# A change to a kernel

A Trainium2 kernel in Tile. Each change is traced through the code before it is run; then its result is given, and at the end why.

## The inputs

From the reference program:

~~~python
D_MODEL = 1024
BATCH = 1
SEQ = 1024
DEPTH = 2
A_HEAD_DIM = 64
A_Q_HEADS = 8
A_KV_HEADS = 2
WINDOW = 128
ROPE_THETA = 10000.0
B_HEADS = 4
B_HEAD_DIM = 128
B_CONV = 4
B_CHUNK = 64
LRU_WIDTH = D_MODEL
LRU_BLOCKS = 4
LRU_CONV = 4
LRU_C = 8.0
D_FF = 4 * D_MODEL
A_Q_W = A_Q_HEADS * A_HEAD_DIM
A_KV_W = A_KV_HEADS * A_HEAD_DIM
B_W = B_HEADS * B_HEAD_DIM
HYB_SPLITS = (A_Q_W, A_KV_W, A_KV_W, 3 * B_W, B_W, B_HEADS, B_HEADS)
HYB_PROJ = A_Q_W + 2 * A_KV_W + 4 * B_W + 2 * B_HEADS
MIX_W = A_Q_W + B_W
N_HYB = (DEPTH + 1) // 2
N_REC = DEPTH // 2
DN_ALPHA = (2 * DEPTH) ** 0.25
DN_BETA = (8 * DEPTH) ** -0.25
LN_EPS = 1e-5
NORM_EPS = 1e-6
kernel_name = 'hybrid_swa_deltanet_rglru_deepnorm_trunk'
~~~

The reference program's inputs, by name, type and shape:

~~~text
x: float32 [1, 1024, 1024]
hyb_w_in: float32 [1, 1024, 2824]
hyb_sinks: float32 [1, 8]
hyb_conv_w: float32 [1, 4, 1536]
hyb_a_log: float32 [1, 4]
hyb_dt_bias: float32 [1, 4]
hyb_norm_w: float32 [1, 128]
hyb_w_out: float32 [1, 1024, 1024]
rec_w_in: float32 [1, 1024, 2048]
rec_conv_w: float32 [1, 4, 1024]
rec_conv_b: float32 [1, 1024]
rec_w_a: float32 [1, 4, 256, 256]
rec_b_a: float32 [1, 1024]
rec_w_x: float32 [1, 4, 256, 256]
rec_b_x: float32 [1, 1024]
rec_lambda: float32 [1, 1024]
rec_w_out: float32 [1, 1024, 1024]
ln1_g: float32 [2, 1024]
ln1_b: float32 [2, 1024]
mlp_w1: float32 [2, 1024, 4096]
mlp_w2: float32 [2, 4096, 1024]
ln2_g: float32 [2, 1024]
ln2_b: float32 [2, 1024]
~~~

## The kernel

This version passes the check below. Parts that the changes do not touch are left out, as marked.

~~~python
from contextlib import ExitStack
import numpy as np
import concourse.bass as bass
from concourse import mybir
from concourse._compat import with_exitstack
F32 = mybir.dt.float32
F32R = mybir.dt.float32r
I32 = mybir.dt.int32
AF = mybir.ActivationFunctionType
ALU = mybir.AluOpType
AX = mybir.AxisListType
PSUM = bass.MemoryType.PSUM
P = 128
D = 1024
T = 1024
CH = 512
# ... lines 17 to 35 stand in the diff
    V, G, S, PE = nc.vector, nc.gpsimd, nc.scalar, nc.tensor
    cpool = ctx.enter_context(tc.tile_pool(name="cpool", bufs=1))
    gpool = ctx.enter_context(tc.tile_pool(name="gpool", bufs=14))
    wpool = ctx.enter_context(tc.tile_pool(name="wpool", bufs=2))
    tpool = ctx.enter_context(tc.tile_pool(name="tpool", bufs=14))
    pmm = ctx.enter_context(tc.tile_pool(name="pmm", bufs=4, space=PSUM))
    pmx = ctx.enter_context(tc.tile_pool(name="pmx", bufs=4, space=PSUM))
    dpool = ctx.enter_context(tc.tile_pool(name="dpool", bufs=1, space=bass.MemoryType.DRAM))
    uid = [0]
    def nm(s):
        uid[0] += 1
        return f"{s}_{uid[0]}"
    def gran(dt=F32):
# ... lines 49 to 54 stand in the diff
        return pmm.tile([P, 512], F32, tag="mm", name=nm("mm"))
    def mx_ps():
        return pmx.tile([P, 512], F32, tag="mx", name=nm("mx"))
    def v4(a):
        return a.rearrange("p (a b) -> p a b", a=4)
    def bc_last(a, n):
# ... lines 61 to 78 stand in the diff
    nsink, nexpa, rcs, rcn, hba, hbx = (kc[:, a:a + n] for a, n in
                                         ((0, 8), (8, 4), (12, 8), (20, 8), (28, 8), (36, 8)))
    V.tensor_scalar(nsink, W["sinks"], -1.0, None, ALU.mult)
    S.activation(nexpa, W["alog"], AF.Exp)
    V.tensor_scalar(nexpa, nexpa, -1.0, None, ALU.mult)
    V.tensor_scalar(hba, W["rba"], 0.5, None, ALU.mult)
    V.tensor_scalar(hbx, W["rbx"], 0.5, None, ALU.mult)
    scp = {}
    def softplus(o, x, n):
        t = cpool.tile([P, 6, 16], F32, name=nm("spt"), tag="spt")[:, :, :n]
        ab, e, d, z, z2, p = (t[:, i, :] for i in range(6))
        V.scalar_tensor_tensor(ab, x, -1.0, x, ALU.mult, ALU.max)
        S.activation(e, ab, AF.Exp, scale=-1.0)
        V.tensor_scalar(d, e, 2.0, None, ALU.add)
# ... lines 93 to 96 left out
        for k in (15, 13, 11, 9, 7, 5, 3):
            V.scalar_tensor_tensor(p, p, 1.0 / k, z2, ALU.add, ALU.mult)
        V.scalar_tensor_tensor(p, p, 1.0, z, ALU.add, ALU.mult)
        V.tensor_scalar(ab, x, 0.0, None, ALU.max)
        V.scalar_tensor_tensor(o, p, 2.0, ab, ALU.mult, ALU.add)
    def rsqrt(w, x, t, scale=1.0):
        V.tensor_scalar(w.bitcast(I32), x.bitcast(I32), -0.5, RSQRT_MAGIC, ALU.mult, ALU.add)
        c = 1.0
        for _ in range(3):
# ... lines 106 to 110 left out
            V.scalar_tensor_tensor(w, t, 3.0 * c * c, w, ALU.subtract, ALU.mult)
            c = -2.0 * c * c * c
        V.tensor_scalar(w, w, scale / c, None, ALU.mult)
    nlam = kc[:, 44:52]
    V.tensor_scalar(nlam, W["lam"], -1.0, None, ALU.mult)
    softplus(rcs, nlam, 8)
    V.tensor_scalar(rcn, rcs, 4.0, None, ALU.mult)
    V.tensor_scalar(rcs, rcs, -4.0, None, ALU.mult)
    wcount = [0]
    def wblock(src, n=1024):
        st = wpool.tile([P, 1024], F32, tag="ws", name=nm("ws"), bufs=3)[:, :n]
        nc.sync.dma_start(st, src)
# ... lines 123 to 128 stand in the diff
            S.copy(h, st)
        if wcount[0] % 4 == 0:
            G.tensor_tensor(l, st, h, ALU.subtract)
# ... lines 132 to 160 stand in the diff
                              I["xT"][:, 2 * k2:2 * k2 + 2, c * CH:(c + 1) * CH])
            for j in range(2):
# ... lines 163 to 178 stand in the diff
                for t in range(NT):
# ... lines 180 to 186 stand in the diff
        nc.scalar.dma_start(t[:, :1024], I["ln"][2 * which:2 * which + 1, :].to_broadcast([P, 1024]))
        nc.scalar.dma_start(t[:, 1024:], I["ln"][2 * which + 1:2 * which + 2, :].to_broadcast([P, 1024]))
        return t
    def layernorm(v, g, yT, n):
        st = cpool.tile([P, 24], F32, tag="lns", name=nm("lns"), bufs=4)
# ... lines 192 to 194 left out
        V.tensor_scalar(st[:, 14:15], st[:, 13:14], LN_EPS, None, ALU.add)
        rsqrt(st[:, 15:16], st[:, 14:15], st[:, 16:17])
        V.scalar_tensor_tensor(v, v, st[:, 12:13], g[:, :1024], ALU.subtract, ALU.mult)
        V.scalar_tensor_tensor(v, v, st[:, 15:16], g[:, 1024:], ALU.mult, ALU.add)
        if yT is not None:
            for q in range(2):
                ps = mx_ps()
                for k in range(4):
                    f = (4 * q + k) * P
                    PE.transpose(ps[:, k * P:(k + 1) * P], v[:, f:f + P], ident)
                h, l = yT.quad(q, n)
                split_ps(h, l, v4(ps))
    def ytile(yg, n):
        return yg[n // 2][:, (n % 2) * 1024:(n % 2 + 1) * 1024]
    def mlp(layer, c, yT, yg):
        w1, w2 = I[f"w1_{layer}"], I[f"w2_{layer}"]
        for e in range(8):
# ... lines 212 to 221 stand in the diff
                sh.append(h)
                sl.append(l)
                yield
            for half in range(2):
                ps = [mm_ps() for _ in range(NT)]
                for p in range(2):
                    wh, wl = wblock(w2[(e * 2 + half) * 2 + p])
                    for j in range(2):
                        f = 2 * p + j
                        for n in range(NT):
                            a, b = n * P, (n + 1) * P
                            mm3(ps[n], sh[f][:, a:b], sl[f][:, a:b], wh[:, j * 512:(j + 1) * 512],
                                wl[:, j * 512:(j + 1) * 512], f == 0, f == 3)
                    if p == 1:
                        for n in range(NT):
                            y = ytile(yg, n)[:, half * 512:(half + 1) * 512]
                            if e == 0:
# ... lines 239 to 276 stand in the diff
        xv = x.rearrange("p (h d) -> p h d", d=32)
        av = a.rearrange("p (h d) -> p h d", d=32)
        bv = b.rearrange("p (h d) -> p h d", d=32)
        G.tensor_tensor(av, xv, cs, ALU.mult)
        V.tensor_tensor(bv, xv, sn, ALU.mult)
# ... lines 282 to 293 stand in the diff
        qT = a
# ... lines 295 to 305 stand in the diff
        mx, nmx, den, es = (sc[:, i * 8:(i + 1) * 8] for i in range(4))
        yield
        pm = []
        for gp in range(2):
            ps = [mx_ps().rearrange("p (g k) -> p g k", g=2) for _ in range(2)]
            for g2 in range(2):
                g = 2 * gp + g2
                for i, (kk, _) in enumerate(keys):
                    for h in range(2):
# ... lines 315 to 321 stand in the diff
                                           ALU.add, ALU.max, mx[:, i:i + 1])
                pm.append(pt)
        V.scalar_tensor_tensor(nmx, mx, -0.125, nsink, ALU.mult, ALU.min)
        V.tensor_tensor(es, W["sinks"], nmx, ALU.add)
        S.activation(es, es, AF.Exp)
        yield
        for m in range(4):
            for g2 in range(2):
                i = 2 * (2 * (m // 2) + g2) + m % 2
                S.activation(pm[m][:, g2, :w], pm[m][:, g2, :w], AF.Exp, bias=nmx[:, i:i + 1], scale=0.125,
                             accum_out=den[:, i:i + 1])
# ... lines 333 to 366 stand in the diff
    def delta_scalars(c, st):
        t = cpool.tile([P, 5, 4, NT], F32, tag="dsc", name=nm("dsc"), bufs=2)
        bl = st["ba"][:, :, 0:4].rearrange("p n h -> p h n")
        al = st["ba"][:, :, 4:8].rearrange("p n h -> p h n")
        beta, g, eG, et, el = (t[:, i] for i in range(5))
        S.activation(beta, bl, AF.Tanh, scale=0.5)
        V.tensor_scalar(beta, beta, 0.5, 0.5, ALU.mult, ALU.add)
        V.tensor_tensor(g, al, bc_last(W["dt"], NT), ALU.add)
        gf = g.rearrange("p h n -> p (h n)")
        softplus(gf, gf, 16)
        V.tensor_tensor(g, g, bc_last(nexpa, NT), ALU.mult)
        ps = mx_ps()
        for i, m in enumerate((U, M1, ones)):
            PE.matmul(ps[:, i * 16:(i + 1) * 16], m, gf, start=True, stop=True)
        S.activation(t[:, 2:5].rearrange("p a h n -> p (a h n)"), ps[:, :48], AF.Exp)
        st["beta"], st["g"], st["eG"], st["et"], st["el"] = beta, g, eG, et, el
# ... lines 383 to 390 stand in the diff
        else:
            G.tensor_scalar(y, raw[:, 0:512], wt(0), bias, ALU.mult, ALU.add)
        G.tensor_tensor(y, y, tmp, ALU.add)
        for j in range(2, 4):
            V.scalar_tensor_tensor(y, raw[:, j:j + 512], wt(j), y, ALU.mult, ALU.add)
    def head_front(c, h, x, d):
        for j, name in enumerate("kqv"):
            ps = proj_fm(I["hin_fm"][h * 4 + j], x)
            i = h * 3 + j
            raw = t2w()
            if c == 0:
                G.memset(raw[:, 0:3], 0.0)
            else:
                G.tensor_copy(raw[:, 0:3], halo[:, i, :])
# ... lines 405 to 413 stand in the diff
            yield
    def head_mid(c, h, st, d, oT, x):
        k, q, vv = d["k"], d["q"], d["v"]
        beta, g, eG, et, el, neG = (st[n][:, h, :] for n in ("beta", "g", "eG", "et", "el", "neG"))
# ... lines 418 to 493 stand in the diff
        for n in range(NT):
            a = slice(n * P, (n + 1) * P)
            pt = mx_ps()
            first = c == 0 and n == 0
            R = sv[:, a]
            if not first:
                PE.matmul(pt[:, 0:P], k[:, a], Sh, start=True, stop=True)
                PE.matmul(pt[:, P:2 * P], q[:, a], Sh, start=True, stop=True)
                V.scalar_tensor_tensor(R, pt[:, 0:P], neG[:, n:n + 1], R, ALU.mult, ALU.add)
                S.activation(O[:, a], pt[:, P:2 * P], AF.Copy, scale=eG[:, n:n + 1])
            PE.matmul(pt[:, 2 * P:3 * P], X[:, a], R, start=True, stop=True)
            S.activation(vt[:, a], pt[:, 2 * P:3 * P], AF.Copy, scale=bb[:, n:n + 1])
            PE.matmul(pt[:, 0:P], kt[:, a], vt[:, a], start=True, stop=True)
            PE.matmul(pt[:, 3 * P:], QK[:, a], vt[:, a], start=True, stop=True)
            if first:
                V.tensor_copy(Sh, pt[:, 0:P])
                V.tensor_copy(O[:, a], pt[:, 3 * P:])
            else:
                V.scalar_tensor_tensor(Sh, Sh, el[:, n:n + 1], pt[:, 0:P], ALU.mult, ALU.add)
# ... lines 513 to 519 stand in the diff
        for n in range(NT):
            a = slice(n * P, (n + 1) * P)
            S.activation(M[:, a], O[:, a], AF.Square, accum_out=sso[:, n:n + 1])
        rq = rho[:, 4:8]
        V.tensor_tensor(v2, sso, rq, ALU.mult)
        V.tensor_tensor(v2, v2, rq, ALU.mult)
        V.tensor_scalar(v2, v2, 1.0 / (128.0 * 128.0), EPS, ALU.mult, ALU.add)
        rsqrt(rs, v2, tmp[:, 0:4], scale=0.5 * 128.0 ** -0.5)
        V.tensor_tensor(rs, rs, rq, ALU.mult)
        G.tensor_tensor(v4(O), v4(O), bc_last(rs, P), ALU.mult)
        ps = mx_ps()
        for n in range(NT):
            a = slice(n * P, (n + 1) * P)
            PE.transpose(ps[:, a], O[:, a], ident)
        V.scalar_tensor_tensor(z, ps, W["nw"], z, ALU.mult, ALU.mult)
        S.copy(oT.h(4 + h), z)
        V.tensor_tensor(oT.l(4 + h), z, oT.h(4 + h), ALU.subtract)
        yield
    rhalo = cpool.tile([P, 8, 3], F32, name="rhalo")
    rlast = cpool.tile([P, 8], F32, name="rlast")
    def rec_block(c, b, x, hT):
        xc, xch, xcl = [], [], []
        for j in range(2):
            i = 2 * b + j
            ps = proj_fm(I["rin"][4 * b + j], x)
            raw = t2w()
            if c == 0:
                G.memset(raw[:, 0:3], 0.0)
            else:
                G.tensor_copy(raw[:, 0:3], rhalo[:, i, :])
            S.copy(raw[:, 3:515], ps)
            if c == 0:
# ... lines 552 to 560 stand in the diff
            xch.append(h)
            xcl.append(l)
            yield
        wh, wl = wblock(I["rg"][b])
        whv = wh.rearrange("p (g k c) -> p g k c", g=2, k=2)
        wlv = wl.rearrange("p (g k c) -> p g k c", g=2, k=2)
        for j in range(2):
            i = 2 * b + j
            gp = []
            for g in range(2):
# ... lines 571 to 574 left out
                gp.append(ps)
            r, a = t2(), t2()
            S.activation(r, gp[0], AF.Tanh, bias=hba[:, i:i + 1], scale=0.5)
            iv = t2()
            S.activation(iv, gp[1], AF.Tanh, bias=hbx[:, i:i + 1], scale=0.5)
            S.activation(a, r, AF.Exp, bias=rcs[:, i:i + 1], scale=rcs[:, i:i + 1])
            S.activation(r, r, AF.Tanh, bias=rcn[:, i:i + 1], scale=rcn[:, i:i + 1])
# ... lines 582 to 592 left out
            yield
            ps = proj_fm(I["rin"][4 * b + 2 + j], x)
            g2 = t2()
            S.activation(g2, ps, AF.Square)
            V.scalar_tensor_tensor(g2, g2, 1.0 / GELU_C, ps, ALU.add, ALU.mult)
            S.activation(g2, g2, AF.Tanh, scale=GELU_C * GELU_S)
            V.scalar_tensor_tensor(g2, g2, 1.0, ps, ALU.add, ALU.mult)
            V.scalar_tensor_tensor(g2, g2, 0.5, hh, ALU.mult, ALU.mult)
            S.copy(hT.h(i), g2)
            V.tensor_tensor(hT.l(i), g2, hT.h(i), ALU.subtract)
            yield
    def run(gen):
        for _ in gen:
            pass
    def weave(main, side, n_main, n_side):
        done = 0
        for i, _ in enumerate(main):
            want = (i + 1) * n_side / n_main
            while side is not None and done < want:
                if next(side, "end") == "end":
                    side = None
# ... lines 614 to 653 stand in the diff
            y = ytile(yg, n)
            layernorm(y, g, yT, n)
# ... lines 656 to 687 stand in the diff
def _tm(w, width):
    k, n = w.shape
    return np.ascontiguousarray(
        w.reshape(k // 256, 2, P, n // width, width).transpose(3, 0, 2, 1, 4).reshape(-1, P, 2 * width))
def _layout(inputs):
    a = {k: np.asarray(v) for k, v in inputs.items()}
    r = {}
    x = a["x"][0]
    r["x"] = np.ascontiguousarray(x)
    r["xT"] = np.ascontiguousarray(x.T.reshape(KT, P, T).transpose(1, 0, 2))
    w = a["hyb_w_in"][0]
    qc = np.array([(kv * 4 + g) * 64 + d for g in range(4) for kv in range(2) for d in range(64)])
    r["hin_q"] = _tm(w[:, qc], 512)
    r["hin_kv"] = _tm(np.concatenate([w[:, 512:768], w[:, 2816:2824]], axis=1), 264)
    qkv = w[:, 768:2304]
    cols, taps = [], []
    for h in range(4):
        for off in (512, 0, 1024):
            cols.append(768 + off + h * P + np.arange(P))
            taps.append(off + h * P + np.arange(P))
        cols.append(2304 + h * P + np.arange(P))
# ... lines 709 to 726 left out
    def put(name, v):
        o, n = SM[name]
        sm[:, o:o + n] = v
# ... lines 730 to 733 left out
    put("hcw", a["hyb_conv_w"][0][:, np.concatenate(taps)].reshape(4, 12, P).transpose(2, 1, 0).reshape(P, 48))
    put("rcw", a["rec_conv_w"][0].reshape(4, 8, P).transpose(2, 1, 0).reshape(P, 32))
    for n, k in (("rcb", "rec_conv_b"), ("rba", "rec_b_a"), ("rbx", "rec_b_x"), ("lam", "rec_lambda")):
        put(n, a[k][0].reshape(8, P).T)
    r["small"] = sm
    r["consts"] = _consts()
    return r
def _consts():
    c = np.zeros((P, CM_W), np.float32)
    i = np.arange(P)
    def put(name, v):
        o, n = CM[name]
        c[:, o:o + n] = v
    put("ident", np.eye(P))
    put("U", i[:, None] <= i[None, :])
    put("M1", i[:, None] > i[None, :])
    q, k = i[:, None], i[None, :]
    put("amask", np.concatenate([np.where(k > q, 0.0, NEG), np.where(k <= q, 0.0, NEG)], axis=1))
    half = 32
    f = np.float32
    inv = f(10000.0) ** (-np.arange(half, dtype=f) / f(half))
# ... lines 755 to 763 stand in the diff
    import concourse.tile as _tile
    from concourse.bass_utils import run_bass_kernel_spmd as _run
    nc = _bacc.Bacc("TRN2", target_bir_lowering=False, num_devices=1)
    arrays = _layout(inputs)
    aps = {k: nc.dram_tensor(k, v.shape, mybir.dt.from_np(v.dtype), kind="ExternalInput").ap()
           for k, v in arrays.items()}
    out = nc.dram_tensor("out", (T, D), F32, kind="ExternalOutput").ap()
# ... lines 771 to 773 left out
    return r.results[0]["out"].reshape(1, T, D)
~~~

## The check

Each version is built for the chip and then run in the instruction-level simulator with its race detector on. The run must end, and the outputs must be finite and agree with the reference within bounds. A version can fail by a data race, a semaphore race, a deadlock, NaN or inf, wrong values, a read of memory that it has not written, or a refusal by the build. The simulator fills memory that was never written with NaN and refuses most reads of bytes that still belong to an earlier tile. Tile gives a tile its slot at its first write; tiles of one tag take their slots in the order in which the code first writes them, while other ready work may be reordered; a deadlock over slots is found when the kernel is built.

## Change 1, to the kernel above

~~~diff
--- before.py
+++ after.py
@@ -17,19 +17,22 @@
 NT = CH // P
 KT = D // P
 ALPHA = 4 ** 0.25
+LEAD = 40
+LAG = 3
 LN_EPS = 1e-5
 EPS = 1e-6
 NEG = -1.0e30
 RSQRT_MAGIC = 1597463007.0
 GELU_C = 0.044715
 GELU_S = 0.7978845608028654
-LEVELS = (1, 2, 4, 8, 16, 32, 64)
+LEVELS = (2, 4, 8, 16)
 SM = dict(sinks=(0, 8), alog=(8, 4), dt=(12, 4), nw=(16, 1), hcw=(17, 48), rcw=(65, 32), rcb=(97, 8),
           rba=(105, 8), rbx=(113, 8), lam=(121, 8))
 SM_W = 129
-CM = dict(ident=(0, 128), U=(128, 128), M1=(256, 128), amask=(384, 256), cos=(640, 256), sin=(896, 256))
-CM_LVL = 1152
-CM_W = CM_LVL + len(LEVELS) * 128
+CM = dict(ident=(0, 128), U=(128, 128), M1=(256, 128), amask=(384, 256), cos=(640, 256), sin=(896, 256),
+          blk=(1152, 128), nm1=(1280, 32), eye=(1312, 32))
+CM_LVL = 1344
+CM_W = CM_LVL + len(LEVELS) * 32
 @with_exitstack
 def trunk(ctx: ExitStack, tc, I, out):
     nc = tc.nc
@@ -49,6 +52,8 @@
         return gpool.tile([P, 2048], dt, tag="g", name=nm("g"))
     def t2(dt=F32):
         return tpool.tile([P, 516], dt, tag="t", name=nm("t"))[:, :512]
+    def s2t(dt=F32):
+        return tpool.tile([P, 516], dt, tag="s", name=nm("s"), bufs=10)[:, :512]
     def t2w():
         return tpool.tile([P, 516], F32, tag="t", name=nm("t"))
     def mm_ps():
@@ -61,18 +66,14 @@
         return a.unsqueeze(2).to_broadcast([P, a.shape[1], n])
     def bc_mid(a, n):
         return a.unsqueeze(1).to_broadcast([P, n, a.shape[1]])
-    csb = cpool.tile([P, CM_LVL], F32, name="csb")
-    nc.scalar.dma_start(csb, I["consts"][:, :CM_LVL])
-    lst = gran()[:, :CM_W - CM_LVL]
-    nc.scalar.dma_start(lst, I["consts"][:, CM_LVL:])
-    lsb = cpool.tile([P, CM_W - CM_LVL], mybir.dt.bfloat16, name="lsb")
-    V.tensor_copy(lsb, lst)
+    csb = cpool.tile([P, CM_W], F32, name="csb")
+    nc.scalar.dma_start(csb, I["consts"])
     sm = cpool.tile([P, SM_W], F32, name="sm")
     nc.scalar.dma_start(sm, I["small"])
     C = {k: csb[:, o:o + n] for k, (o, n) in CM.items()}
     W = {k: sm[:, o:o + n] for k, (o, n) in SM.items()}
     ident, U, M1 = C["ident"], C["U"], C["M1"]
-    lvl = {b: lsb[:, i * 128:(i + 1) * 128] for i, b in enumerate(LEVELS)}
+    lvl = {b: csb[:, CM_LVL + i * 32:CM_LVL + (i + 1) * 32] for i, b in enumerate(LEVELS)}
     ones = cpool.tile([P, P], F32, name="ones")
     G.memset(ones, 1.0)
     kc = cpool.tile([P, 64], F32, name="kc")
@@ -123,6 +124,7 @@
         h = wpool.tile([P, 1024], F32R, tag="wh", name=nm("wh"))[:, :n]
         l = wpool.tile([P, 1024], F32R, tag="wl", name=nm("wl"))[:, :n]
         wcount[0] += 1
+        unit()
         if wcount[0] % 3 == 0:
             V.tensor_copy(h, st)
         else:
@@ -132,29 +134,34 @@
         else:
             V.tensor_tensor(l, st, h, ALU.subtract)
         return h, l
+    NOSYNC = mybir.DependencyInfo(mybir.DependencyClass.NoSync, mybir.DependencyReason.SCHED_ONLY)
+    dense = dict(last=None, prev=None)
+    def unit():
+        dense["prev"] = dense["last"]
     def mm3(ps, lh, ll, rh, rl, start, stop):
-        PE.matmul(ps, lh, rh, start=start, stop=False)
+        first = PE.matmul(ps, lh, rh, start=start, stop=False)
+        if dense["prev"] is not None:
+            tc.add_manual_dep(first.ins, dense["prev"].ins.name, NOSYNC, reason="dense order")
         PE.matmul(ps, lh, rl, start=False, stop=False)
-        PE.matmul(ps, ll, rh, start=False, stop=stop)
+        dense["last"] = PE.matmul(ps, ll, rh, start=False, stop=stop)
     class ActT:
         def __init__(self):
-            self.hg = [gran(F32R) for _ in range(2)]
-            self.lg = [gran(F32R) for _ in range(2)]
-        def _v(self, g, k, a, b):
-            return g[k // 4].rearrange("p (k t) -> p k t", k=4)[:, k % 4, a:b]
+            self.g = {}
+        def _g(self, hl, q):
+            if (hl, q) not in self.g:
+                self.g[hl, q] = gran(F32R)
+            return self.g[hl, q].rearrange("p (k t) -> p k t", k=4)
         def h(self, k, a=0, b=CH):
-            return self._v(self.hg, k, a, b)
+            return self._g("h", k // 4)[:, k % 4, a:b]
         def l(self, k, a=0, b=CH):
-            return self._v(self.lg, k, a, b)
+            return self._g("l", k // 4)[:, k % 4, a:b]
         def quad(self, q, n):
             a, b = n * P, (n + 1) * P
-            return (self.hg[q].rearrange("p (k t) -> p k t", k=4)[:, :, a:b],
-                    self.lg[q].rearrange("p (k t) -> p k t", k=4)[:, :, a:b])
+            return self._g("h", q)[:, :, a:b], self._g("l", q)[:, :, a:b]
     def split_ps(h, l, ps):
         S.copy(h, ps)
         V.tensor_tensor(l, ps, h, ALU.subtract)
-    def load_xT(c):
-        x = ActT()
+    def load_xT(c, x):
         for k2 in range(KT // 2):
             st = wpool.tile([P, 1024], F32, tag="ws", name=nm("ws"), bufs=3)[:, :1024]
             nc.sync.dma_start(st.rearrange("p (k t) -> p k t", k=2),
@@ -163,16 +170,18 @@
                 k = 2 * k2 + j
                 S.copy(x.h(k), st[:, j * 512:(j + 1) * 512])
                 V.tensor_tensor(x.l(k), st[:, j * 512:(j + 1) * 512], x.h(k), ALU.subtract)
-        return x
+            yield
     def proj_fm(src, x):
         wh, wl = wblock(src)
         ps = mm_ps()
         for k in range(KT):
             mm3(ps, wh[:, k * P:(k + 1) * P], wl[:, k * P:(k + 1) * P], x.h(k), x.l(k), k == 0, k == KT - 1)
         return ps
-    def proj_tm(srcs, x, n, nk=KT):
+    def proj_tm(srcs, x, n, nk=KT, pre=None):
         ps = [mm_ps() for _ in range(NT)]
         for k2, src in enumerate(srcs):
+            if pre is not None:
+                next(pre, None)
             wh, wl = wblock(src, 2 * n)
             for j in range(2):
                 k = 2 * k2 + j
@@ -180,7 +189,7 @@
                     a, b = t * P, (t + 1) * P
                     mm3(ps[t][:, :n], x.h(k, a, b), x.l(k, a, b), wh[:, j * n:(j + 1) * n],
                         wl[:, j * n:(j + 1) * n], k == 0, k == nk - 1)
-            yield ps
+        return ps
     gb = {}
     def load_gb(which):
         t = gran()
@@ -212,10 +221,9 @@
             sh, sl = [], []
             for f in range(4):
                 ps = proj_fm(w1[e * 4 + f], yT)
-                r = tpool.tile([P, 512], F32, tag="r", name=nm("r"), bufs=2)
+                r = s2t()
                 S.activation(r, ps, AF.Relu)
-                h = tpool.tile([P, 512], F32R, tag="sh", name=nm("sh"), bufs=4)
-                l = tpool.tile([P, 512], F32R, tag="sl", name=nm("sl"), bufs=4)
+                h, l = s2t(F32R), s2t(F32R)
                 S.activation(h, r, AF.Square)
                 G.tensor_tensor(r, r, r, ALU.mult)
                 V.tensor_tensor(l, r, h, ALU.subtract)
@@ -239,38 +247,41 @@
                                 V.scalar_tensor_tensor(y, y, ALPHA, ps[n], ALU.mult, ALU.add)
                             else:
                                 V.tensor_tensor(y, y, ps[n], ALU.add)
-                    yield
-    def out_proj(w, oT, resid, g, yT):
+                yield
+    def out_proj(w, oT, resid, g, yT, res):
         yg = [gran() for _ in range(2)]
+        res["yg"] = yg
         for n in range(NT):
             nc.scalar.dma_start(ytile(yg, n), resid(n))
         for half in range(2):
-            for ps in proj_tm([w[half * 4 + i] for i in range(4)], oT, 512):
-                yield
+            ps = proj_tm([w[half * 4 + i] for i in range(4)], oT, 512)
             for n in range(NT):
                 y = ytile(yg, n)[:, half * 512:(half + 1) * 512]
                 V.scalar_tensor_tensor(y, y, ALPHA, ps[n], ALU.mult, ALU.add)
+            yield
         for n in range(NT):
             layernorm(ytile(yg, n), g, yT, n)
-        out_proj.yg = yg
+            yield
     att = dict(kT=None, v=None)
-    def attn_proj(c, x, st):
-        for ps in proj_tm([I["hin_q"][i] for i in range(4)], x, 512):
-            yield
-        st["q"] = []
-        for n in range(NT):
-            q = t2()
-            S.copy(q, ps[n])
-            st["q"].append(q)
-        for ps in proj_tm([I["hin_kv"][i] for i in range(4)], x, 264):
-            yield
+    def q_proj(c, x, st):
+        ps = proj_tm([I["hin_q"][i] for i in range(4)], x, 512)
+        qg = gran()
+        st["q"] = [qg[:, n * 512:(n + 1) * 512] for n in range(NT)]
+        for n in range(NT):
+            S.copy(st["q"][n], ps[n])
+        yield
+    def kv_proj(c, x, st, pre):
+        ps = proj_tm([I["hin_kv"][i] for i in range(4)], x, 264, pre=pre)
         st["ba"] = cpool.tile([P, NT, 8], F32, tag="ba", name=nm("ba"), bufs=2)
-        st["kv"] = []
-        for n in range(NT):
-            kv = cpool.tile([P, 256], F32, tag="kv", name=nm("kv"), bufs=5)
-            S.copy(kv, ps[n][:, :256])
+        st["k"] = cpool.tile([P, NT, P], F32, tag="kraw", name=nm("kraw"))
+        st["v"] = []
+        for n in range(NT):
+            v = cpool.tile([P, P], F32, tag="vraw", name=nm("vraw"), bufs=5)
+            S.copy(st["k"][:, n, :], ps[n][:, :128])
+            S.copy(v, ps[n][:, 128:256])
             S.copy(st["ba"][:, n, :], ps[n][:, 256:264])
-            st["kv"].append(kv)
+            st["v"].append(v)
+        yield
     def rope(x, nh, t, a, b):
         cs = C["cos"].rearrange("p (t d) -> p t d", t=8)[:, t, :].unsqueeze(1).to_broadcast([P, 2 * nh, 32])
         sn = C["sin"].rearrange("p (t d) -> p t d", t=8)[:, t, :].unsqueeze(1).to_broadcast([P, 2 * nh, 32])
@@ -282,12 +293,15 @@
         x4, a4, b4 = (z.rearrange("p (h s d) -> p h s d", s=2, d=32) for z in (x, a, b))
         V.tensor_tensor(x4[:, :, 0, :], a4[:, :, 0, :], b4[:, :, 1, :], ALU.subtract)
         V.tensor_tensor(x4[:, :, 1, :], a4[:, :, 1, :], b4[:, :, 0, :], ALU.add)
-    def attn_block(c, n, st, oT):
+    def bass_gh(a, m):
+        v = a.rearrange("p (gp g h) -> p gp g h", gp=2, g=2)
+        return v[:, m // 2, :, m % 2]
+    def attn_block(c, n, st, oT, tl):
         t = c * NT + n
-        q, kv = st["q"][n], st["kv"][n]
-        a, b = t2(), t2()
+        q, kr, vr = st["q"][n], st["k"][:, n, :], st["v"][n]
+        a, b = tl(), tl()
         rope(q, 8, t, a, b)
-        rope(kv[:, :128], 2, t, a[:, :128], b[:, :128])
+        rope(kr, 2, t, a[:, :128], b[:, :128])
         ps = mx_ps()
         for g in range(4):
             PE.transpose(ps[:, g * P:(g + 1) * P], q[:, g * P:(g + 1) * P], ident)
@@ -295,11 +309,11 @@
         S.copy(qT, ps)
         kT = cpool.tile([P, P], F32, tag="kT", name=nm("kT"), bufs=3)
         ps = mx_ps()
-        PE.transpose(ps[:, :P], kv[:, :128], ident)
+        PE.transpose(ps[:, :P], kr, ident)
         V.tensor_copy(kT, ps[:, :P])
         pk, pv = att["kT"], att["v"]
-        keys = ([(pk, pv)] if pk is not None else []) + [(kT, kv)]
-        att["kT"], att["v"] = kT, kv
+        keys = ([(pk, pv)] if pk is not None else []) + [(kT, vr)]
+        att["kT"], att["v"] = kT, vr
         k0 = 2 - len(keys)
         w = len(keys) * P
         sc = cpool.tile([P, 40], F32, tag="asc", name=nm("asc"), bufs=2)
@@ -315,7 +329,7 @@
                         PE.matmul(ps[h][:, g2, i * P:(i + 1) * P], qT[h * 64:(h + 1) * 64, g * P:(g + 1) * P],
                                   kk[h * 64:(h + 1) * 64, :], start=True, stop=True)
             for h in range(2):
-                pt = t2().rearrange("p (g k) -> p g k", g=2)
+                pt = tl().rearrange("p (g k) -> p g k", g=2)
                 for g2 in range(2):
                     i = 2 * (2 * gp + g2) + h
                     V.tensor_tensor_reduce(pt[:, g2, :w], ps[h][:, g2, :w], C["amask"][:, k0 * P:], 1.0, NEG,
@@ -333,34 +347,21 @@
         V.tensor_tensor(den, den, es, ALU.add)
         V.reciprocal(den, den)
         yield
+        for m in range(4):
+            r = bass_gh(den, m).unsqueeze(2).to_broadcast([P, 2, w])
+            G.tensor_tensor(pm[m][:, :, :w], pm[m][:, :, :w], r, ALU.mult)
         po = mx_ps()
-        for m in range(4):
-            ps = mx_ps()
-            for g2 in range(2):
-                for i in range(len(keys)):
-                    j = 2 * g2 + i
-                    PE.transpose(ps[:, j * P:(j + 1) * P], pm[m][:, g2, i * P:(i + 1) * P], ident)
-            pT = pm[m].rearrange("p h k -> p (h k)")
-            cp = S.copy if m % 2 else V.tensor_copy
-            if len(keys) == 2:
-                cp(pT, ps)
-            else:
-                cp(pT[:, 0:P], ps[:, 0:P])
-                cp(pT[:, 2 * P:3 * P], ps[:, 2 * P:3 * P])
-            for g2 in range(2):
-                hd = 2 * (2 * (m // 2) + g2) + m % 2
-                for i, (_, vv) in enumerate(keys):
-                    j = 2 * g2 + i
-                    PE.matmul(po[:, hd * 64:(hd + 1) * 64], pT[:, j * P:(j + 1) * P],
-                              vv[:, P + (m % 2) * 64:P + (m % 2 + 1) * 64], start=(i == 0), stop=(i == len(keys) - 1))
-        o = q
-        V.tensor_tensor(o.rearrange("p (h d) -> p h d", d=64), po.rearrange("p (h d) -> p h d", d=64),
-                        bc_last(den, 64), ALU.mult)
-        ps = mx_ps()
-        for g in range(4):
-            PE.transpose(ps[:, g * P:(g + 1) * P], o[:, g * P:(g + 1) * P], ident)
+        for i, (_, vv) in enumerate(keys):
+            for h in range(2):
+                ps = mx_ps()
+                for g in range(4):
+                    PE.transpose(ps[:, g * P:(g + 1) * P], pm[2 * (g // 2) + h][:, g % 2, i * P:(i + 1) * P], ident)
+                pT = tl()
+                (S.copy if h else V.tensor_copy)(pT, ps)
+                PE.matmul(po[h * 64:(h + 1) * 64, :], vv[:, h * 64:(h + 1) * 64], pT, start=(i == 0),
+                          stop=(i == len(keys) - 1))
         h, l = oT.quad(0, n)
-        split_ps(h, l, v4(ps))
+        split_ps(h, l, v4(po))
         yield
     halo = cpool.tile([P, 12, 3], F32, name="halo")
     Sst = [cpool.tile([P, P], F32, name=f"S{h}") for h in range(4)]
@@ -383,8 +384,7 @@
         neG = cpool.tile([P, 4, NT], F32, tag="neG", name=nm("neG"), bufs=2)
         V.tensor_scalar(neG, eG, -1.0, None, ALU.mult)
         st["neG"] = neG
-    def conv4(raw, y, wt, bias=None):
-        tmp = t2()
+    def conv4(raw, y, tmp, wt, bias=None):
         G.tensor_scalar(tmp, raw[:, 1:513], wt(1), None, ALU.mult)
         if bias is None:
             G.tensor_scalar(y, raw[:, 0:512], wt(0), None, ALU.mult)
@@ -405,9 +405,8 @@
             S.copy(raw[:, 3:515], ps)
             if c == 0:
                 G.tensor_copy(halo[:, i, :], raw[:, 512:515])
-            y = t2()
-            conv4(raw, y, lambda k: W["hcw"][:, i * 4 + k:i * 4 + k + 1])
-            u = t2()
+            y, u = t2(), t2()
+            conv4(raw, y, u, lambda k: W["hcw"][:, i * 4 + k:i * 4 + k + 1])
             S.activation(u, y, AF.Tanh, scale=0.5)
             V.scalar_tensor_tensor(u, u, 1.0, y, ALU.add, ALU.mult)
             d[name] = u
@@ -418,76 +417,106 @@
         sc = cpool.tile([P, 64], F32, tag="hsc", name=nm("hsc"), bufs=2)
         s2, rho, tmp = sc[:, 0:8], sc[:, 8:16], sc[:, 16:24]
         sh, bb, sso, v2, rs = (sc[:, 24 + 4 * i:28 + 4 * i] for i in range(5))
-        ps = mx_ps()
+        XC = t2()
+        Bc, Xc, Tc, Mc = (XC[:, i * P:(i + 1) * P] for i in range(4))
+        kt = t2()
         for i, u in enumerate((k, q)):
-            sq = t2()
-            S.activation(sq, u, AF.Square)
+            ps = mx_ps()
             for n in range(NT):
-                PE.matmul(ps[:, 4 * i + n:4 * i + n + 1], sq[:, n * P:(n + 1) * P], ones[:, 0:1], start=True, stop=True)
-        V.tensor_scalar(s2, ps[:, :8], 4.0 * EPS, None, ALU.add)
+                PE.transpose(ps[:, n * P:(n + 1) * P], u[:, n * P:(n + 1) * P], ident)
+            if i == 0:
+                V.tensor_tensor(v4(kt), v4(ps), bc_last(et, P), ALU.mult)
+            for n in range(NT):
+                S.activation(XC[:, n * P:(n + 1) * P], ps[:, n * P:(n + 1) * P], AF.Square,
+                             accum_out=s2[:, 4 * i + n:4 * i + n + 1])
+        V.tensor_scalar(s2, s2, 4.0 * EPS, None, ALU.add)
         rsqrt(rho, s2, tmp)
         V.scalar_tensor_tensor(sh, s2[:, 0:4], 0.5, rho[:, 0:4], ALU.mult, ALU.mult)
         V.tensor_tensor(bb, rho[:, 0:4], rho[:, 0:4], ALU.mult)
         V.tensor_tensor(bb, bb, beta, ALU.mult)
         yield
-        ps = mx_ps()
-        for n in range(NT):
-            PE.transpose(ps[:, n * P:(n + 1) * P], k[:, n * P:(n + 1) * P], ident)
-        kt = t2()
-        V.tensor_tensor(v4(kt), v4(ps), bc_last(et, P), ALU.mult)
+        E = t2()
+        G.tensor_tensor(v4(E), bc_mid(U, 4), bc_last(g, P), ALU.mult)
+        ps = mx_ps()
+        PE.matmul(ps, M1, E, start=True, stop=True)
+        S.activation(E, ps, AF.Exp)
+        pk = mx_ps()
+        for n in range(NT):
+            PE.matmul(pk[:, n * P:(n + 1) * P], k[:, n * P:(n + 1) * P], k[:, n * P:(n + 1) * P], start=True, stop=True)
+        pq = mx_ps()
+        for n in range(NT):
+            PE.matmul(pq[:, n * P:(n + 1) * P], k[:, n * P:(n + 1) * P], q[:, n * P:(n + 1) * P], start=True, stop=True)
+        yield
+        QK = t2()
+        V.tensor_tensor(QK, pq, E, ALU.mult)
+        G.tensor_tensor(v4(QK), v4(QK), bc_mid(U, 4), ALU.mult)
+        B = E
+        for n in range(NT):
+            a = slice(n * P, (n + 1) * P)
+            V.scalar_tensor_tensor(B[:, a], pk[:, a], bb[:, n:n + 1], E[:, a], ALU.mult, ALU.mult)
         ps = mx_ps()
         for n in range(NT):
             PE.transpose(ps[:, n * P:(n + 1) * P], vv[:, n * P:(n + 1) * P], ident)
         sv = vv
         V.tensor_tensor(v4(sv), v4(ps), bc_last(sh, P), ALU.mult)
-        E = t2()
-        G.tensor_tensor(v4(E), bc_mid(U, 4), bc_last(g, P), ALU.mult)
-        ps = mx_ps()
-        PE.matmul(ps, M1, E, start=True, stop=True)
-        S.activation(E, ps, AF.Exp)
-        G.tensor_tensor(v4(E), v4(E), bc_mid(U, 4), ALU.mult)
-        yield
-        pq = mx_ps()
-        for n in range(NT):
-            PE.matmul(pq[:, n * P:(n + 1) * P], k[:, n * P:(n + 1) * P], q[:, n * P:(n + 1) * P], start=True, stop=True)
-        QK = t2()
-        V.tensor_tensor(QK, pq, E, ALU.mult)
-        pk = mx_ps()
-        for n in range(NT):
-            PE.matmul(pk[:, n * P:(n + 1) * P], k[:, n * P:(n + 1) * P], k[:, n * P:(n + 1) * P], start=True, stop=True)
-        G.tensor_tensor(v4(E), v4(E), bc_last(bb, P), ALU.mult)
-        B = E
-        V.tensor_tensor(B, pk, E, ALU.mult)
-        yield
-        ps = mx_ps()
-        for n in range(NT):
-            PE.transpose(ps[:, n * P:(n + 1) * P], B[:, n * P:(n + 1) * P], ident)
-        M, X, Tm = t2(), t2(), t2()
-        V.tensor_tensor(v4(M), v4(ps), bc_mid(lvl[1], 4), ALU.mult)
-        G.tensor_tensor(v4(Tm), bc_mid(ident, 4), v4(M), ALU.subtract)
-        ps = mx_ps()
-        for n in range(NT):
-            PE.transpose(ps[:, n * P:(n + 1) * P], Tm[:, n * P:(n + 1) * P], ident)
-        V.tensor_copy(X, ps)
-        yield
-        for b in LEVELS[1:]:
+        yield
+        Bcv, Xcv, Tcv, Mcv = (z.rearrange("p (n c) -> p n c", n=4) for z in (Bc, Xc, Tc, Mc))
+        Bv = v4(B)
+        grp = [slice(32 * i, 32 * i + 32) for i in range(4)]
+        for i in range(4):
+            (S.copy if i % 2 else G.tensor_copy)(Bcv[grp[i]], Bv[grp[i], :, grp[i]])
+        V.tensor_tensor(Xcv, Bcv, bc_mid(C["nm1"], 4), ALU.mult)
+        V.tensor_tensor(Xcv, Xcv, bc_mid(C["eye"], 4), ALU.add)
+        V.transpose(Tc, Xc)
+        for b in LEVELS:
             ps = mx_ps()
             for n in range(NT):
-                a = slice(n * P, (n + 1) * P)
-                PE.matmul(ps[:, a], B[:, a], Tm[:, a], start=True, stop=True)
-            V.tensor_tensor(v4(M), v4(ps), bc_mid(lvl[b], 4), ALU.mult)
-            p3 = mx_ps()
+                for i in range(4):
+                    PE.matmul(ps[grp[i], n * 32:n * 32 + 32], Bcv[grp[i], n, :], Tcv[grp[i], n, :], start=True, stop=True)
+            V.tensor_tensor(Mcv, ps[:, :P].rearrange("p (n c) -> p n c", n=4), bc_mid(lvl[b], 4), ALU.mult)
             for n in range(NT):
-                a = slice(n * P, (n + 1) * P)
-                PE.matmul(p3[:, a], M[:, a], X[:, a], start=True, stop=True)
-            if b != LEVELS[-1]:
-                p2 = mx_ps()
-                for n in range(NT):
-                    a = slice(n * P, (n + 1) * P)
-                    PE.matmul(p2[:, a], X[:, a], M[:, a], start=True, stop=True)
-                V.tensor_tensor(Tm, Tm, p2, ALU.subtract)
-            V.tensor_tensor(X, X, p3, ALU.subtract)
-            yield
+                for i in range(4):
+                    PE.matmul(ps[grp[i], P + n * 32:P + n * 32 + 32], Mcv[grp[i], n, :], Xcv[grp[i], n, :], start=True,
+                              stop=True)
+            V.tensor_tensor(Xc, Xc, ps[:, P:2 * P], ALU.subtract)
+            V.transpose(Tc, Xc)
+            yield
+        X = t2()
+        Xv = v4(X)
+        V.tensor_tensor(X.rearrange("p (n b c) -> p n b c", n=4, b=4), Xcv.unsqueeze(2).to_broadcast([P, 4, 4, 32]),
+                        C["blk"].rearrange("p (b c) -> p b c", b=4).unsqueeze(1).to_broadcast([P, 4, 4, 32]), ALU.mult)
+        ps = mx_ps()
+        psv = ps[:, :P].rearrange("p (n c) -> p n c", n=4)
+        for e in (0, 2):
+            for n in range(NT):
+                PE.matmul(psv[grp[e + 1], n, :], Bv[grp[e], n, grp[e + 1]], Tcv[grp[e], n, :], start=True, stop=True)
+        V.tensor_copy(Mcv[grp[1]], psv[grp[1]])
+        S.copy(Mcv[grp[3]], psv[grp[3]])
+        for e in (0, 2):
+            for n in range(NT):
+                PE.matmul(ps[grp[e], P + n * 32:P + n * 32 + 32], Mcv[grp[e + 1], n, :], Xcv[grp[e + 1], n, :], start=True,
+                          stop=True)
+        ps2v = ps[:, P:2 * P].rearrange("p (n c) -> p n c", n=4)
+        V.tensor_scalar(Xv[grp[0], :, grp[1]], ps2v[grp[0]], -1.0, None, ALU.mult)
+        S.activation(Xv[grp[2], :, grp[3]], ps2v[grp[2]], AF.Copy, scale=-1.0)
+        yield
+        TT = t2()
+        Tq = TT[0:64, 0:256].rearrange("p (n c) -> p n c", n=4)
+        Mq = TT[64:128, 0:256].rearrange("p (n c) -> p n c", n=4)
+        ps = mx_ps()
+        for n in range(NT):
+            PE.transpose(ps[0:64, n * 64:n * 64 + 64], Xv[0:64, n, 0:64], ident[0:64, 0:64])
+        V.tensor_copy(TT[0:64, 0:256], ps[0:64, 0:256])
+        ps = mx_ps()
+        for n in range(NT):
+            PE.matmul(ps[64:128, n * 64:n * 64 + 64], Bv[0:64, n, 64:128], Tq[:, n, :], start=True, stop=True)
+        V.tensor_copy(TT[64:128, 0:256], ps[64:128, 0:256])
+        ps = mx_ps()
+        for n in range(NT):
+            PE.matmul(ps[0:64, n * 64:n * 64 + 64], Mq[:, n, :], Xv[64:128, n, 64:128], start=True, stop=True)
+        V.tensor_scalar(Xv[0:64, :, 64:128], ps[0:64, 0:256].rearrange("p (n c) -> p n c", n=4), -1.0, None, ALU.mult)
+        yield
+        M, Tm = XC, E
         vt = M
         O = Tm
         Sh = Sst[h]
@@ -513,7 +542,7 @@
                 V.tensor_tensor(O[:, a], O[:, a], pt[:, 3 * P:], ALU.add)
             yield
         ps = proj_fm(I["hin_fm"][h * 4 + 3], x)
-        z = t2()
+        z = TT
         S.activation(z, ps, AF.Tanh, scale=0.5)
         V.scalar_tensor_tensor(z, z, 1.0, ps, ALU.add, ALU.mult)
         yield
@@ -552,9 +581,10 @@
                 G.tensor_copy(rhalo[:, i, :], raw[:, 512:515])
             y = t2()
             wt = lambda k: W["rcw"][:, i * 4 + k:i * 4 + k + 1]
-            conv4(raw, y, wt, W["rcb"][:, i:i + 1])
             h = t2(F32R)
             l = t2(F32R)
+            tmp = t2()
+            conv4(raw, y, tmp, wt, W["rcb"][:, i:i + 1])
             S.copy(h, y)
             V.tensor_tensor(l, y, h, ALU.subtract)
             xc.append(y)
@@ -614,40 +644,37 @@
                 done += 1
         if side is not None:
             run(side)
-    def hybrid(c, x, oT, st):
-        yield from attn_proj(c, x, st)
-        delta_scalars(c, st)
+    def heads(c, st, x, oT, fill):
         d = [dict() for _ in range(4)]
-        f = head_front(c, 0, x, d[0])
-        for n in range(NT):
-            for _ in attn_block(c, n, st, oT):
-                yield
-            if n > 0 and next(f, "end") != "end":
-                yield
-        yield from f
+        yield from head_front(c, 0, x, d[0])
         for h in range(4):
+            st["h"] = h
             f = head_front(c, h + 1, x, d[h + 1]) if h < 3 else iter(())
             for i, _ in enumerate(head_mid(c, h, st, d[h], oT, x)):
                 yield
                 if i >= 2 and i % 3 == 0 and next(f, "end") != "end":
                     yield
+                if next(fill, "end") != "end":
+                    yield
             yield from f
-    N_HYB = 8 + 4 + 16 + 16 + 4 * 17
-    N_MLP = 64
-    N_REC = 4 * 6
-    y2 = [dpool.tile([CH, D], F32, name=f"y2_{c}", tag=f"y2_{c}") for c in range(2)]
-    xT = [load_xT(0), None]
-    st = [dict(), dict()]
-    oT = [ActT(), None]
-    hyA = hybrid(0, xT[0], oT[0], st[0])
-    run(hyA)
-    xT[1] = load_xT(1)
-    g = load_gb(0)
-    yT = ActT()
-    run(out_proj(I["hout"], oT[0], lambda n: I["x"][n * P:(n + 1) * P, :], g, yT))
-    ygA, yTA = out_proj.yg, yT
-    oT[1] = ActT()
-    weave(mlp(0, 0, yTA, ygA), hybrid(1, xT[1], oT[1], st[1]), N_MLP - 4, N_HYB)
+    def attention(c, x, st, oT, tl):
+        yield from q_proj(c, x, st)
+        for n in range(NT):
+            yield from attn_block(c, n, st, oT, tl)
+    def hybrid(c, x, oT, st, overlap):
+        yield from kv_proj(c, x, st, load_xT(c, x))
+        delta_scalars(c, st)
+        a = attention(c, x, st, oT, s2t if overlap else t2)
+        if overlap:
+            yield from heads(c, st, x, oT, a)
+            yield from a
+        else:
+            yield from heads(c, st, x, oT, iter(()))
+            yield from a
+    def mixed_in(w, oT, resid, which, res):
+        g = load_gb(which)
+        res["yT"] = ActT()
+        yield from out_proj(w, oT, resid, g, res["yT"], res)
     def ln2(layer, yg, c, yT, spill):
         g = load_gb(2 * layer + 1)
         for n in range(NT):
@@ -656,32 +683,42 @@
             dst = y2[c] if spill else out
             r0 = n * P if spill else c * CH + n * P
             nc.scalar.dma_start(dst[r0:r0 + P, :], y)
-    g = load_gb(0)
-    yT = ActT()
-    run(out_proj(I["hout"], oT[1], lambda n: I["x"][CH + n * P:CH + (n + 1) * P, :], g, yT))
-    ygB, yTB = out_proj.yg, yT
-    y2TA = ActT()
-    ln2(0, ygA, 0, y2TA, True)
+            yield
+    def seq(*gs):
+        for g in gs:
+            yield from g
     def rec(c, x, hT):
         for b in range(4):
             yield from rec_block(c, b, x, hT)
-    hT = ActT()
-    weave(mlp(0, 1, yTB, ygB), rec(0, y2TA, hT), N_MLP - 8, N_REC)
-    g = load_gb(2)
-    yT = ActT()
-    run(out_proj(I["rout"], hT, lambda n: y2[0][n * P:(n + 1) * P, :], g, yT))
-    ygA, yTA = out_proj.yg, yT
-    y2TB = ActT()
-    ln2(0, ygB, 1, y2TB, True)
-    hT = ActT()
-    weave(mlp(1, 0, yTA, ygA), rec(1, y2TB, hT), N_MLP - 8, N_REC)
-    g = load_gb(2)
-    yT = ActT()
-    run(out_proj(I["rout"], hT, lambda n: y2[1][n * P:(n + 1) * P, :], g, yT))
-    ygB, yTB = out_proj.yg, yT
-    ln2(1, ygA, 0, None, False)
-    run(mlp(1, 1, yTB, ygB))
-    ln2(1, ygB, 1, None, False)
+    y2 = [dpool.tile([CH, D], F32, name=f"y2_{c}", tag=f"y2_{c}") for c in range(2)]
+    xT = [ActT(), ActT()]
+    oT = [ActT(), ActT()]
+    st = [dict(), dict()]
+    r = [[dict(), dict()], [dict(), dict()]]
+    def xres(c):
+        return lambda n: I["x"][c * CH + n * P:c * CH + (n + 1) * P, :]
+    def y2res(c):
+        return lambda n: y2[c][n * P:(n + 1) * P, :]
+    N_HYB = 1 + 1 + 16 + 12 + 4 * 17
+    hyA = hybrid(0, xT[0], oT[0], st[0], True)
+    hyB = seq(hybrid(1, xT[1], oT[1], st[1], False), mixed_in(I["hout"], oT[1], xres(1), 0, r[0][1]))
+    nb = 0
+    for _ in hyA:
+        if st[0].get("h") == 3:
+            next(hyB)
+            nb += 1
+    run(mixed_in(I["hout"], oT[0], xres(0), 0, r[0][0]))
+    weave(mlp(0, 0, r[0][0]["yT"], r[0][0]["yg"]), hyB, 48, N_HYB + 6 - nb)
+    def rec_side(c):
+        hT, yT = ActT(), ActT()
+        yield from ln2(0, r[0][c]["yg"], c, yT, True)
+        yield from rec(c, yT, hT)
+        yield from mixed_in(I["rout"], hT, y2res(c), 2, r[1][c])
+    N_REC = 4 + 4 * 6 + 6
+    weave(mlp(0, 1, r[0][1]["yT"], r[0][1]["yg"]), rec_side(0), 48 - 8, N_REC)
+    weave(mlp(1, 0, r[1][0]["yT"], r[1][0]["yg"]), rec_side(1), 48 - 8, N_REC)
+    weave(mlp(1, 1, r[1][1]["yT"], r[1][1]["yg"]), ln2(1, r[1][0]["yg"], 0, None, False), 48, 48)
+    run(ln2(1, r[1][1]["yg"], 1, None, False))
 def _fm(w):
     k, n = w.shape
     return np.ascontiguousarray(w.reshape(k // P, P, n // P, P).transpose(2, 1, 0, 3).reshape(n // P, P, k))
@@ -755,9 +792,13 @@
     ang = np.arange(T, dtype=f)[:, None] * inv[None, :].astype(f)
     put("cos", np.cos(ang).astype(f).reshape(8, P, 32).transpose(1, 0, 2).reshape(P, 256))
     put("sin", np.sin(ang).astype(f).reshape(8, P, 32).transpose(1, 0, 2).reshape(P, 256))
+    put("blk", q // 32 == k // 32)
+    r, c32 = (i % 32)[:, None], np.arange(32)[None, :]
+    put("eye", r == c32)
+    put("nm1", np.where((r % 2 == 0) & (c32 == r + 1), -1.0, 0.0))
     for j, b in enumerate(LEVELS):
-        m = (q // (2 * b) == k // (2 * b)) & (q % (2 * b) >= b) & (k % (2 * b) < b)
-        c[:, CM_LVL + j * 128:CM_LVL + (j + 1) * 128] = m
+        m = (r // (2 * b) == c32 // (2 * b)) & (r % (2 * b) >= b) & (c32 % (2 * b) < b)
+        c[:, CM_LVL + j * 32:CM_LVL + (j + 1) * 32] = m
     return c
 def kernel(**inputs):
     import concourse.bacc as _bacc
~~~

### Trace

**Step 1, the hunks in order.**
- Constants: `LEVELS` becomes four levels. `blk`, `nm1` and `eye` are added. `CM_W` = 1344 + 4*32 = 1472. `LEAD` and `LAG` are named and not used in printed lines.
- `s2t`: new tag "s" in `tpool`, `bufs=10`. Tag "t" keeps the pool's 14.
- `csb` holds all constants in F32; `lsb` goes.
- `wblock`/`mm3`: NoSync edges between dense units.
- `ActT`: lazy `gran` tiles. `load_xT` becomes a generator, stepped by `proj_tm(pre=)`.
- `mlp`: tags r, sh and sl are replaced by "s", with one yield per half.
- `out_proj`, `q_proj`, `kv_proj`: the `kraw` tag (1 buffer) and the `vraw` tag (5) replace kv. q lives in a `gran`.
- `attn_block`: temporaries from `tl`, transposed PV product, output in `po`.
- `conv4`: `tmp` is passed in.
- `head_mid`: 32-wide block inverse in `XC`, then merges through `X` and `TT`.
- `rec_block`: allocation order of h, l and tmp.
- Driver: chunk 1's hybrid is woven into the last head of chunk 0.
- `_consts`: fills the new columns.

**Step 2, constants.** blk covers 1152..1280, nm1 1280..1312, eye 1312..1344, and levels 1344..1472. `_consts` writes each before the input DMA. For level b=2, row 2 and column 0 give a one, the lower half of a 4-block. The first level, b=1, is handled by `nm1`: upper entries with r even and c = r+1 are -1, so Xc = I - upper(B), and `V.transpose` gives Tc. The forms agree with X = T transposed.

**Step 3, space.** The "s" tag takes 10*2080 = 20800 bytes (2064 padded to a multiple of 32) against the old 20480. `csb` is 5888 against 4608+1792 = 6400. kraw plus vraw is 2048+2560 = 4608 against kv's 5120. The net is 704 bytes less, so capacity is not exceeded by growth.

**Step 4, 32-partition operands.** `PE.matmul(ps[grp[i], ...], Bcv[grp[i], n, :], Tcv[grp[i], n, :])` starts operands and output at 0, 32, 64 or 96, the positions the Trainium skill's TensorE page allows. In the merges, `Bv[grp[e]]` and `Tcv[grp[e]]` share partitions and the output sits at grp[e+1]. In the second product, `Mcv[grp[e+1]]` and `Xcv[grp[e+1]]` share theirs. The 64-wide merge pairs `Mq` at 64..127 with `Xv[64:128]`. No pairing is mismatched.

**Step 5, are the x tiles complete before use?** `next(pre, None)` comes before each of the four `wblock` calls. Trip 0 writes k=0 and 1, and trip 3 writes k=6 and 7. `kv_proj` precedes heads and q_proj, so all eight exist by then.

**Step 6, kraw with one buffer.** Does chunk 1 write it while chunk 0 still has reads to come? Attention yields 1 + 4*4 = 17 times. `fill` is stepped after every `head_mid` yield. Counting those yields: after bb (y0), after pq (y1), after sv (y2), four levels (y3 to y6), the 32-merge (y7), the 64-merge (y8), four chunks (y9 to y12), z (y13), end (y14). That is 15 per head. Attention ends during head 1, and hyB starts at h == 3. For vraw, 8 tiles over 5 buffers keep tile 3 for chunk 1's first block: tiles 4 to 7 take the free slot and those of 0, 1 and 2.

**Step 7, tag "t" inside chunk 0 alone.** By y8 a head holds u_k, u_q, u_v, XC, kt, E, QK, X and TT: 9 tiles. The next front is stepped at i = 3, 6 and 9. At i=9 it holds 2 earlier u tiles plus raw, y and u, so 9+2+3 = 14. This fits exactly.

**Step 8, tag "t" once hyB runs.** The loop is `for _ in hyA: if st[0].get("h") == 3: next(hyB)`. In head 3 the front is `iter(())` and fill is exhausted, so hyA yields exactly once per `head_mid` yield. Call head 3 of chunk 0 A, and chunk 1's head 0 B.
- A y0: k, q, v, XC, kt = 5. B step 1: `kv_proj`, no t tile.
- A y1: E, 6. B step 2: `delta_scalars`, then front k with raw, y, u, peak 9; one remains.
- A y2: QK, 7. B step 3: front q, peak 7+1+3 = 11; two remain.
- A y3: 7. B step 4: front v, peak 12; three remain.
- A y4: 7. B step 5: `XC = t2()` and `kt = t2()`, B has 5, total 12.
- A y5: 7. B step 6: `E = t2()`, B has 6, total 13.
- A y6: 7. B step 7: `QK = t2()`, B has 7, total 14.
- A, segment y7: `X = t2()` is first written by `V.tensor_tensor(X.rearrange(...), Xcv...)`. It is the fifteenth tile.

**Step 9, can any of the fourteen be released first?** The scheduler may run later ready work, so last uses matter.
- A's k: `PE.matmul(pt[:, 0:P], k[:, a], Sh, ...)` for n ≥ 1. A's q: the matching product. That Sh comes from `vt`, which comes from `PE.matmul(..., X[:, a], R, ...)`, so both need X.
- A's sv is R in the same product, and kt and QK multiply vt. XC is read by the write of X and again as vt. E is read by the merges as `Bv` and again as O.
- B's seven have the same last uses, behind B's own `X = t2()`, which is written in a later step. Tiles of one tag are first written in code order, so B's X cannot overtake A's X.

The raw and y tiles of B's fronts are already excluded. The "s" tag does not relieve this: `head_mid` calls `t2`, and the fronts that `heads` steps call `t2` and `t2w`, both of tag `t`. Every slot therefore waits on an X that has no slot.

**Step 10, the remaining places.** gpool near the start of hyB: xT0 4, oT0 4, xT1 4 = 12 of 14. During the first mlp: yT 4, yg 2, x 4, oT1's l and h for q=1 2 = 12; qg makes 13. Both fit. The NoSync edges go from the first product of each `mm3` call back to the previous unit's last product, traced earlier, so alone they form no cycle. `po` rows 0..63 and 64..127 are different quadrants of one bank, so each `start=True` clears only its own.

**Step 11, weighing.** No printed new operand breaks a stated partition rule, and the numerical construction holds where traced. The slot demand of 15 against 14 for tag "t" does not depend on schedule, because all fourteen holders need an X tile before release. The forecast is that the build finds a slot deadlock at head 3 of chunk 0, before any simulation of values.

Verdict before the run: it deadlocks (chance of passing: 5 in 100).

### Result

The version deadlocked.

~~~text
DeadlockException: Deadlock detected!
Tile t_400_3061 (needed by I-3062, InstTensorTensor from kernel.py::486) is waiting for a slot of tag 't' of pool 'tpool' (bufs=14); all of that tag's slots are held by t_286_2104, t_296_2256, t_310_2349, t_320_2452, t_321_2453, t_354_2658, t_368_2738, t_369_2746, t_377_2794, t_385_2880, t_388_2925, t_389_2926, t_393_2997, t_398_3048.
Tile wh_453_3558 (needed by I-3560, InstTensorCopy from kernel.py::129) is waiting for a slot of tag 'wh' of pool 'wpool' (bufs=2); all of that tag's slots are held by wh_447_3498, wh_450_3528.
Tile mm_443_3493 (needed by I-3505, InstMatmult from kernel.py::142) is waiting for a slot of tag 'mm' of pool 'pmm' (bufs=4); all of that tag's slots are held by mm_410_3152, mm_424_3343, mm_431_3386, mm_442_3492.
Tile ws_465_3654 (needed by I-3655, InstDMACopy from kernel.py::123) is waiting for a slot of tag 'ws' of pool 'wpool' (bufs=3); all of that tag's slots are held by ws_452_3556, ws_455_3586, ws_462_3624.
If the tiles on a line above must be live at the same time, raise bufs= for their tag or give some of them another tag.
  line 812, in kernel: with _tile.TileContext(nc) as tc:
~~~

## Trying a fix

Steps 8 and 9 found this fault. `t_400_3061` is the fifteenth tile of tag `t`, head 3's `X`; the fourteen listed holders are the seven of A and the seven of B. The `wh`, `mm` and `ws` waits follow from it. The driver must bound how far `hyB` runs ahead.

~~~diff
--- before.py
+++ after.py
@@ -705,5 +705,5 @@
     nb = 0
     for _ in hyA:
-        if st[0].get("h") == 3:
+        if st[0].get("h") == 3 and nb < 4:
             next(hyB)
             nb += 1
~~~

After four steps B keeps only its three u tiles. Its third front peaks at 7 + 5 = 12 beside A, and A's `X` and `TT` bring A to 9, so 12 of 14. Space is unchanged, and `N_HYB + 6 - nb` moves the remaining steps into the first mlp, which uses tag `s`. The gpool count stays at 13 there and at most 14 later. The main risk is a numerical or race fault that the failed build hid. Chance of passing: 82 in 100.

The patched version passed the check.

The run confirms that holding `hyB` to four steps removes the slot deadlock. It does not show that four is the largest safe limit, and the patched version was not run on a chip. The patch cures the fault for the check: the demand for tag `t` beside head 3 falls to 12 of 14. It gives up the overlap of chunk 1's `head_mid` with chunk 0's last head and keeps the rest of the change. A bound on `hyB` was not the only possible remedy: the message also names more buffers for the tag or another tag for some of its tiles, and neither was tried.

## Why change 1 failed

The deciding rule comes with the check: tiles of one tag are first written in the order in which the code writes them. A slot wait is therefore safe only if some holder can be released without the waiting tile or any later tile of that tag.

Before the change, `run(hyA)` finished chunk 0's hybrid before chunk 1's began. The later hybrid was woven only with an mlp, whose temporaries had tags of their own, so tag `t` never had to serve two `head_mid` generators interleaved. Only the next head's front was interleaved with a `head_mid`.

On a chip. The build stops while the instructions are being ordered, so no program exists and nothing reaches a chip.

The trace in hindsight. The forecast was right. Step 8 decided it, with a count of tag `t` at each yield, and step 9 made it certain by tying the last use of every holder to an `X`.

The failed build confirms both steps. It does not test the numerical form of step 2 or the PSUM point of step 10. The patched version's pass bears on those in the simulator. Step 4 leaves one point open for a chip: in the level loop, products from four row tiles write one PSUM bank, with only queue order between them. The Trainium skill's PSUM page quotes a vendor rule against different row tiles accessing one bank at the same time, while the collision it reports as measured was within one bank and quadrant. Here each row tile writes a quadrant of its own.

To carry over. When a change interleaves two generators that draw temporaries from one tag, add up both sets of live tiles at each yield. Then, where the sum exceeds the slots, check that at least one holder can be released without the next tile of that tag or any later one.
